# A change to a kernel

A Trainium2 kernel in raw Bass. Each change is traced through the code before it is run; then its result is given, and at the end why.

## The inputs

From the reference program:

~~~python
D_MODEL = 1024
BATCH = 1
SEQ = 1024
DEPTH = 2
DEC_BATCH = 1
DEC_SEQ = 32
PAST_LEN = 2048
CHUNK = 64
HEAD_DIM = 64
A_HEADS = 6
A_KV_HEADS = 2
A_GROUP = A_HEADS // A_KV_HEADS
WINDOW = 128
A_PAST_CHUNKS = WINDOW // CHUNK
B_HEADS = 5
B_PAST_CHUNKS = 8
B_REACH = B_PAST_CHUNKS * CHUNK
B_MAX_REL = 256
B_REL_SIZE = B_MAX_REL + CHUNK
C_HEADS = 5
C_QBLOCK = 128
FORGET_BIAS = 3.0
T5_BUCKETS = 32
T5_MAX_DIST = 128
D_FF = 4 * D_MODEL
ALPHA = (2 * DEPTH) ** 0.25
BETA = (8 * DEPTH) ** -0.25
LN_EPS = 1e-5
RMS_EPS = 1e-6
A_Q_W = A_HEADS * HEAD_DIM
A_KV_W = A_KV_HEADS * HEAD_DIM
B_W = B_HEADS * HEAD_DIM
C_W = C_HEADS * HEAD_DIM
IN_SIZES = (A_Q_W, A_KV_W, A_KV_W, B_W, B_W, B_W, C_W, C_W, C_W, C_HEADS)
IN_W = sum(IN_SIZES)
IN_SPLITS = tuple(sum(IN_SIZES[: i + 1]) for i in range(len(IN_SIZES) - 1))
kernel_name = "hybrid_streaming_encoder_step"
_drawn_inputs = setup_inputs
def setup_inputs(seed: int = 0) -> dict:
    key = jax.random.key(seed)
    ks = jax.random.split(key, 32)
    f32 = jnp.float32
    def nrm(k, shape, s=1.0):
        return s * jax.random.normal(k, shape, f32)
    la = min(WINDOW, PAST_LEN)
    lb = min(B_REACH, PAST_LEN)
    return {
        "x_prompt": nrm(ks[0], (BATCH, SEQ, D_MODEL)),
        "x_sample": nrm(ks[1], (DEC_BATCH, DEC_SEQ, D_MODEL)),
        "cache_a_k": nrm(ks[2], (DEPTH, DEC_BATCH, la, A_KV_HEADS, HEAD_DIM)),
        "cache_a_v": nrm(ks[3], (DEPTH, DEC_BATCH, la, A_KV_HEADS, HEAD_DIM)),
        "cache_b_k": nrm(ks[4], (DEPTH, DEC_BATCH, lb, B_HEADS, HEAD_DIM)),
        "cache_b_v": nrm(ks[5], (DEPTH, DEC_BATCH, lb, B_HEADS, HEAD_DIM)),
        "cache_c_k": nrm(ks[6], (DEPTH, DEC_BATCH, PAST_LEN, C_HEADS, HEAD_DIM)),
        "cache_c_v": nrm(ks[7], (DEPTH, DEC_BATCH, PAST_LEN, C_HEADS, HEAD_DIM)),
        "cache_c_lf": jax.nn.log_sigmoid(nrm(ks[8], (DEPTH, DEC_BATCH, PAST_LEN, C_HEADS)) + FORGET_BIAS),
        "c_prompt": nrm(ks[9], (BATCH, D_MODEL)),
        "c_sample": nrm(ks[10], (DEC_BATCH, D_MODEL)),
        "w_ada": nrm(ks[11], (DEPTH, D_MODEL, 6 * D_MODEL), D_MODEL ** -0.5),
        "b_ada": nrm(ks[12], (DEPTH, 6 * D_MODEL), 0.02),
        "w_in": nrm(ks[13], (DEPTH, D_MODEL, IN_W), D_MODEL ** -0.5),
        "a_sink": nrm(ks[14], (DEPTH, A_HEADS), 0.5),
        "t5_table": nrm(ks[15], (T5_BUCKETS, A_HEADS), 0.5),
        "b_rel": nrm(ks[16], (DEPTH, B_HEADS, B_REL_SIZE), 0.5),
        "b_f": FORGET_BIAS + nrm(ks[17], (DEPTH, C_HEADS), 0.5),
        "g_out": 1.0 + nrm(ks[18], (DEPTH, D_MODEL), 0.05),
        "w_out": nrm(ks[19], (DEPTH, D_MODEL, D_MODEL), BETA * D_MODEL ** -0.5),
        "ln1_g": 1.0 + nrm(ks[20], (DEPTH, D_MODEL), 0.05),
        "ln1_b": nrm(ks[21], (DEPTH, D_MODEL), 0.02),
        "w1": nrm(ks[22], (DEPTH, D_MODEL, D_FF), D_MODEL ** -0.5),
        "w2": nrm(ks[23], (DEPTH, D_FF, D_MODEL), BETA * D_FF ** -0.5),
        "ln2_g": 1.0 + nrm(ks[24], (DEPTH, D_MODEL), 0.05),
        "ln2_b": nrm(ks[25], (DEPTH, D_MODEL), 0.02),
    }
def setup_inputs(seed=0):
    import zlib
    import numpy as np
    out = dict(_drawn_inputs(seed))
    spreads = {}
    factors = {'cache_c_lf': 4.447, 'a_sink': 8.0, 'g_out': 3.925}
    for name, (base, spread) in spreads.items():
        noise = np.random.default_rng([zlib.crc32(name.encode()), seed]).standard_normal(out[name].shape)
        drawn = base * np.exp(spread * noise) if base else spread * noise
        out[name] = jnp.asarray(drawn.astype(out[name].dtype))
    for name, factor in factors.items():
        out[name] = (out[name] * factor).astype(out[name].dtype)
    return out
~~~

## The kernel

This version passes the check below. Parts that the changes do not touch are left out, as marked.

~~~python
import math
from contextlib import ExitStack
import numpy as np
import concourse.bass as bass
from concourse import mybir
F32 = mybir.dt.float32
F32R = mybir.dt.float32r
ALU = mybir.AluOpType
ACT = mybir.ActivationFunctionType
AX_X = mybir.AxisListType.X
P = 128
D = 1024
KT = D // P
DEPTH = 2
SEQ, DEC = 1024, 32
PAST = 2048
T = SEQ + DEC
NPT = SEQ // P
NTT = NPT + 1
NB = 352
HD = 64
AH, AKV, BH, CH = 6, 2, 5, 5
# ... lines 23 to 29 left out
FF = 4096
MLP_BLK = FF // 256
# ... lines 32 to 34 left out
ADA_B = 24
# ... lines 36 to 40 left out
VC = VF // V_CH
# ... lines 42 to 44 left out
def rows_of(t):
    return P if t < NPT else DEC
def build(nc, io):
# ... lines 48 to 53 left out
    scr_c = nc.dram_tensor("scr_condition", [2, D], F32, kind="Internal").ap()
# ... lines 55 to 65 left out
    def at(name, off, shape, dt=F32):
        assert sbase + off + size(shape) <= limit, (name, sbase + off + size(shape), limit)
        return nc.alloc_sbuf_tensor_at(name, shape, dt, offset=sbase + off)
    with ExitStack() as ctx:
# ... lines 70 to 76 left out
        ident = keep("ident", [P, P])
# ... lines 78 to 83 left out
        mods = keep("mods", [P, 48, 2])
# ... lines 85 to 92 left out
        rsb = keep("tile_rsqrt", [P, 5, 3 * NTT])
        mx = keep("row_max", [P, 4, 6])
        fig = at("row_figures", pos[0], [P, 7, NTT])
        nmx = keep("neg_max", [P, 2 * NPT])
        den = keep("denominator", [P, 2 * NPT])
        esk = keep("exp_sink", [P, 2 * NPT])
        rden = keep("inv_denominator", [P, 2 * NPT])
        W0 = pos[0]
        WB = 4 * VW
# ... lines 102 to 104 left out
        U0 = W0 + 6 * WB
        Q0 = U0 + 67584
        ada_w = [at(f"w_ada{s}", U0 + s * 8192, [P, CW]) for s in range(max(ADA_PE))]
        ada_a = [at(f"w_ada_a{s}", U0 + ADA_PE[0] * 8192 + s * 4096, [P, D]) for s in range(ADA_SLOTS)]
        c_rows = at("c_rows", Q0 + 8448, [P, 2, D])
# ... lines 110 to 117 stand in the diff
        wo_hi = w_hi + [at(f"w_out_hi{s}", Q0 + 8192 + 16384 * s, [P, CW], F32R) for s in range(2)]
        wo_lo = w_lo + [at(f"w_out_lo{s}", Q0 + 16384 + 16384 * s, [P, CW], F32R) for s in range(2)]
        x_all = at("row_tiles", Q0 + 40960, [P, NTT, D])
# ... lines 121 to 132 left out
        g_x, g_u, g_e, g_l = (at(f"gate_{n}", Z0 + 192 * i, [P, NTT, CH]) for i, n in enumerate("xuel"))
        turned = [at(f"turned_tile{s}", Q0 + 4096 * s, [P, SEQ]) for s in range(2)]
# ... lines 135 to 140 stand in the diff
        h_r = [at(f"h_relu{m}", H0 + 33792 + 4224 * m, [P, T]) for m in range(2)]
        v_hl = [at(f"v_parts{s}", U0 + 4096 * s, [P, NPT, 2, HD], F32R) for s in range(2)]
        A0 = U0 + 55296
# ... lines 144 to 174 left out
        sink_two = at("sink_of_two", Q0 + 75264, [2 * DEC, 3])
        psum = ctx.enter_context(nc.psum_tensor("psum", [P, 8, 512], F32))
        lin = [psum[:, 0:3, 0:NB], psum[:, 3:6, 0:NB]]
        wide = [psum[:, 2 * i:2 * i + 2, :].rearrange("p a b -> p (a b)") for i in range(4)]
        tr2 = [w.rearrange("p (b c) -> p b c", c=P) for w in wide]
        all_sems = []
        def S(name):
            s = sem(name)
            all_sems.append(s)
            return s
# ... lines 185 to 187 left out
        class Own:
            def __init__(self, eng, own):
                self.eng, self.own, self.count, self.last = eng, own, counts, None
            def did(self, ins, s=None):
                s = self.own if s is None else s
                ins.then_inc(s, 1)
                self.count[id(s)] = self.count.get(id(s), 0) + 1
                self.last = (s, self.count[id(s)])
            def settle(self):
                self.eng.wait_ge(*self.last)
# ... lines 198 to 204 left out
        ada_in = [sem(f"ada_loaded{s}") for s in range(ADA_SLOTS)]
# ... lines 206 to 213 stand in the diff
                ada_loads[s] += 1
                free = ada_begun + i - len(bufs) + 1 if i >= len(bufs) else 0
                plan.append((lw, m, bufs[s], ada_in[s], 16 * ada_loads[s], free))
# ... lines 217 to 219 left out
        def sp_conditions(sp, stage, l, first=0, last=None):
            for lw, m, buf, loaded, count, free in ada_tiles[stage, l][first:last]:
                if free:
                    sp.wait_ge(ada_used, free)
                sp.dma_start(buf[:], io["w_ada_t"][lw, m]).then_inc(loaded, 16)
        def conditions(own, plan, rows, products):
            for lw, m, buf, loaded, count, free in plan:
                own.eng.wait_ge(loaded, count)
                for c in range(2):
                    if own.last:
                        own.settle()
                    own.did(own.eng.tensor_tensor_reduce(products, buf[:], rows[:, c, :], 1.0, 0.0, ALU.mult, ALU.add,
                                                         mods[:, m, c:c + 1]))
                own.settle()
                own.eng.sem_inc(ada_used, 1)
        def add_bias(own, l, first, last, src, scales):
            for c in range(2):
                own.did(own.eng.tensor_tensor(mods[:, first:last, c], src[:, first:last, c], b_ada[:, l, first:last],
                                              ALU.add))
            if scales is not None:
                own.settle()
                own.did(own.eng.tensor_scalar(mods[:, scales:scales + 8, :], mods[:, scales:scales + 8, :], 1.0, None,
                                              ALU.add))
        raw_in = [S("weights_loaded0"), S("weights_loaded1")]
        raw_free, w_ready, w_used, pool_step = S("raw_free"), S("weights_split"), S("split_free"), S("pool_steps")
# ... lines 245 to 261 left out
        def sp_weights(sp, l, first, count):
            def load(n, s):
                sp.wait_ge(raw_free, n + 1)
                if width(n) == VW:
                    src = io["w_v"][l * V_CH + (n - K_CH)]
                elif isinstance(n, int) and n < K_CH:
                    src = io["w_all"][l * CHUNKS + n]
                else:
                    src = io["w_all"][l * CHUNKS + (n - V_CH)]
                sp.dma_start(raw[s][:, 0:width(n)], src).then_inc(raw_in[s], 16)
            if first < IN_CH:
                for n in range(first, first + count):
                    load(n, n % 2)
            else:
                pairs(sp, first, count, load)
# ... lines 277 to 304 left out
        def tile_stats(own, x, t, done=None):
# ... lines 306 to 313 left out
        def tile_roots(act, w, count, var_ready, log_done, root_ready):
# ... lines 315 to 317 left out
            act.activation(rsb[:, 2, 0:w], rsb[:, 1, 0:w], ACT.Exp, scale=-0.5).then_inc(root_ready, 1)
# ... lines 319 to 328 left out
        def tile_figures(own, eps, count, var_ready, root_ready, done):
            own.settle()
            own.did(own.eng.tensor_scalar(rsb[:, 0, 0:NTT], mvb[:, :, 1], eps, None, ALU.add), var_ready)
            refine_tiles(own, NTT, count, root_ready, None)
# ... lines 333 to 339 stand in the diff
            mm.then_inc(t_turned, 1)
# ... lines 341 to 348 stand in the diff
                    depth(k - 1)
        def turned_project(pe, use, n, s, done):
            def depth(k):
                if k == 0:
                    pe.wait_ge(w_ready, n + 1)
                for m in range(2):
                    c = 256 * k + P * m
                    for b in range(3):
                        for w, a in ((w_hi, u_hi), (w_lo, u_hi), (w_hi, u_lo)):
                            mm = pe.matmul(lin[m][:, b, :], w[s][:, c:c + P], a[:, k, b * NB:(b + 1) * NB],
                                           start=(k == 0 and w is w_hi and a is u_hi), stop=(k == KT - 1 and a is u_lo))
                    if k == KT - 1:
                        mm.then_inc(done, 1)
            turned_feed(pe, use, depth)
        def read_turned_rows(act, use, scale, shift, between=None):
# ... lines 364 to 375 left out
        def split_turned_rows(own, use, scale, shift):
# ... lines 377 to 394 left out
            for k in range(KT):
# ... lines 396 to 399 left out
                dve.tensor_tensor(lo, turned[k % 2][:], hi.bitcast(F32), ALU.subtract).then_inc(t_lo, 1)
        def turn(pe, dst, src, r, done):
            for k in range(KT):
                mm = pe.transpose(dst[:, k, 0:r], src[0:r, k * P:(k + 1) * P], ident[0:r, 0:r])
            mm.then_inc(done, 1)
        t_turned, t_read, t_lo = S("rows_turned"), S("turned_rows_read"), S("turned_rows_low")
        r_var, r_log, r_root, dve_step = S("rows_var"), S("rows_log"), S("rows_root"), S("dve_steps")
# ... lines 407 to 410 left out
                                              S("b_cache_rows_stored"))
# ... lines 412 to 418 stand in the diff
        d_kb, d_qb, d_pool, d_mask, d_sc, d_lg, d_nm, d_ex, d_es = (
# ... lines 420 to 426 left out
        e_kev = [S("e_cache_read_even"), S("e_cache_read_odd")]
        e_ldc, e_ldv = S("e_long_cache_loaded"), S("e_long_values_loaded")
        e_two = S("e_queries_of_two")
        e_bias = [S("e_bias0"), S("e_bias1")]
        e_sc, e_lg, e_nm, e_ex, e_es = S("e_scores"), S("e_logits"), S("e_negmax"), S("e_probs"), S("e_sink")
# ... lines 432 to 435 left out
        f_rms_act = S("f_normed_act")
        f_figures, f_rms_bc, f_sq = S("f_figures"), S("f_normed_bc"), S("f_squares")
        f_rms = S("f_normed")
        f_ln, f_gp, f_gate = S("f_ln_loaded"), S("f_gate_rows"), S("f_gate_read")
        f_var, f_root, f_fig, f_yn, f_x1, f_sum, f_xn = (S("f_variances"), S("f_roots"), S("f_row_figures"), S("f_sum_normed"),
                                                         S("f_x1"), S("f_second_sums"), S("f_x1_normed"))
# ... lines 442 to 448 stand in the diff
        i_read = S("i_turned_read")
        heads = []
        for h in range(AH):
            heads.append(("a", h, h % 3, h // 3, 0, HD * (h // 3), HD * h))
        for h in range(BH):
            heads.append(("b", h, 3 + h // 2, h % 2, 1 + h // 2, 128 + HD * h, 384 + HD * h))
# ... lines 455 to 461 stand in the diff
                r = rows_of(t)
                x = x_all[0:r, t, :]
                eng.tensor_scalar(x, x, rsb[0:r, 4, t:t + 1], rsb[0:r, 3, t:t + 1], ALU.mult, ALU.add).then_inc(done, 1)
        def norm_rows_act(act, tiles, done):
            for t in tiles:
                r = rows_of(t)
                x = x_all[0:r, t, :]
                act.activation(x, x, ACT.Identity, bias=rsb[0:r, 3, t:t + 1], scale=rsb[0:r, 4, t:t + 1]).then_inc(done, 1)
        def sp_chunks(sp, l):
            for s in range(ADA_PE[l]):
                sp.dma_start(ada_w[s][:], io["w_ada_k"][l, s]).then_inc(ada_ch[min(s, ADA_PE[0])], 16)
# ... lines 473 to 596 left out
        for l in range(DEPTH):
# ... lines 598 to 627 left out
            with nc.Block() as block:
                @block.sync
                def _(sp):
                    sp.dma_start(r_x[:], io["cache_lf_rows"][l]).then_inc(b_rld, 16)
                    for name, keep_rows in (("a", WIN - DEC), ("b", REACH - DEC)):
                        for kv in "kv":
                            sp.dma_start(io[f"s_{name}_{kv}"][l, 0, 0:keep_rows].rearrange("t h d -> t (h d)"),
                                         io[f"cache_{name}_{kv}"][l, 0, DEC:DEC + keep_rows].rearrange("t h d -> t (h d)"))\
                                .then_inc(b_out, 16)
                    if l > 0:
                        for c in range(2):
                            sp.dma_start(c_rows[:, c, :], scr_c[c:c + 1, :].broadcast_to([P, D])).then_inc(b_c, 16)
                    def store(kv, t, src, done):
                        r = rows_of(t)
                        for g, c0, w, row in cache_parts(t):
                            dst = io[("p_" if t < NPT else "s_") + f"{g}_{kv}"][l, 0, row:row + r]
                            sp.dma_start(dst.rearrange("t h d -> t (h d)"), src[0:r, c0:c0 + w]).then_inc(done, 16)
# ... lines 645 to 648 left out
                    if l == 0:
                        for h in range(AH):
                            sp.dma_start(scr_a[h:h + 1].rearrange("a (q n) -> a q n", n=EXT_A),
                                         row_a[h:h + 1, :].rearrange("a (q n) -> a q n", q=1).broadcast_to([1, P, EXT_A]))\
                                .then_inc(b_bias, 16)
                    for h in range(l * BH, (l + 1) * BH):
# ... lines 655 to 666 stand in the diff
# ... lines 667 to 674 left out
                    sp.dma_start(io["lf_rows"][l], f_lf[:]).then_inc(b_fout, 16)
# ... lines 676 to 747 left out
                def _(act):
# ... lines 749 to 775 left out
                    for j in range(NTT * V_CH):
# ... lines 777 to 780 left out
                        act.activation(v_tok[0:rows_of(t), t, n * VC:(n + 1) * VC], psum[0:rows_of(t), j % 6, 0:VC],
                                       ACT.Copy).then_inc(b_ev, 1)
                        if t >= 1:
                            sums(8 * n + 18 + t - 1, 8 * n + 18 + t)
                    for q in range(Q_TILES):
# ... lines 786 to 788 left out
                        if q == 0:
                            act.wait_ge(b_gdve, 5)
                            act.activation(g_e[:], g_u[:], ACT.Exp, scale=-1.0).then_inc(b_gact, 1)
# ... lines 792 to 794 left out
                            act.activation(g_u[:], g_l[:], ACT.Exp, scale=-1.0).then_inc(b_gact, 1)
                @block.vector
# ... lines 797 to 802 stand in the diff
                                                   ALU.mult, ALU.add))
                    dve.wait_ge(b_small, 1)
# ... lines 805 to 810 stand in the diff
                        if t >= 1:
                            dve.wait_ge(b_kout, stores_to(t))
                        for half in range(2):
# ... lines 814 to 819 stand in the diff
                    own.settle()
                    dve.wait_ge(b_ev, V_EV)
                    bias = b_f[:].rearrange("p (t h) -> p t h", t=1)
# ... lines 823 to 866 left out
            with nc.Block() as block:
# ... lines 868 to 1058 left out
                def _(dve):
# ... lines 1060 to 1117 left out
                    for k in range(LAST + 4):
# ... lines 1119 to 1121 left out
                            split_probs(k - 2)
# ... lines 1123 to 1133 stand in the diff
                return [(0, w + DEC)] if g != "c" else [(0, 1024), (1024, 1024), (w, DEC)]
# ... lines 1135 to 1147 left out
            KEY_BANK = (5, 7)
# ... lines 1149 to 1152 left out
            with nc.Block() as block:
# ... lines 1154 to 1188 left out
                def _(pe):
                    def turn_keys(g):
                        srcs = key_turns[g][1]
                        if g >= 2:
                            pe.wait_ge(e_kev[g % 2], g // 2)
                        r = srcs[0].shape[1]
                        for b, src in enumerate(srcs):
                            mm = pe.transpose(psum[0:r, KEY_BANK[g % 2], b * P:(b + 1) * P], src, ident[:])
                        mm.then_inc(e_ktr, 1)
# ... lines 1198 to 1222 left out
                    def turn_probs(n):
# ... lines 1224 to 1230 left out
                        pe.transpose(new_probs(n), lg_s[n % 2][0:r, nb * P:nb * P + DEC], ident[0:r, 0:r]).then_inc(e_tr, 1)
                    def attend(n):
# ... lines 1233 to 1237 left out
                        if n >= 1:
                            pe.wait_ge(e_out, sum(len(items_s[q][1]) for q in range(n)))
# ... lines 1240 to 1245 left out
                            .then_inc(e_pv, 1)
# ... lines 1247 to 1270 stand in the diff
                def _(act):
                    load_tables(act)
                    def keys_out(g):
                        dst, src = read_keys(g)
                        act.wait_ge(e_ktr, g + 1)
                        act.activation(dst, src, ACT.Copy).then_inc(e_kev[0], 1)
                    def probs(n):
# ... lines 1278 to 1282 left out
                            act.wait_ge(e_den, n - 3)
# ... lines 1284 to 1290 stand in the diff
                        if n >= 2:
                            act.wait_ge(e_pv, n - 1)
                        act.wait_ge(e_tr, n + 1)
                        act.activation(pt_s[n % 2][:, 0:nb, 0:r],
# ... lines 1295 to 1305 stand in the diff
                            read_turned(k - 1)
                @block.vector
                def _(dve):
                    own = Own(dve, dve_step)
                    def keys_out(g):
                        dst, src = read_keys(g)
                        dve.wait_ge(e_ktr, g + 1)
                        dve.tensor_copy(dst, src).then_inc(e_kev[1], 1)
                    def logits(n):
# ... lines 1315 to 1334 left out
                        top = mx[0:r, n % 4, 0:1]
                        if len(cs) > 1:
# ... lines 1337 to 1343 stand in the diff
                        r = rows_s(n)
# ... lines 1345 to 1351 stand in the diff
                        own.settle()
# ... lines 1353 to 1363 left out
                    for i in range(2):
# ... lines 1365 to 1375 stand in the diff
                            head_out(k - 2)
# ... lines 1377 to 1382 stand in the diff
                    for t in range(NTT):
# ... lines 1384 to 1416 stand in the diff
                    for t in range(NTT):
                        r = rows_of(t)
# ... lines 1419 to 1425 left out
                def _(pe):
                    def gate_rows(c, r, out):
                        for k in range(KT):
                            mm = pe.matmul(out[0:r, k * P:(k + 1) * P], mods[:, 16 + k, c:c + 1].broadcast_to([P, r]), ident[:],
                                           start=True, stop=True)
                        mm.then_inc(f_gp, 1)
                    def depth(t, k, half):
                        r = rows_of(t)
                        c = D * (k % 2) + 512 * half
                        for w, u in ((wo_hi, u_hi), (wo_lo, u_hi), (wo_hi, u_lo)):
                            mm = pe.matmul(bank_pair(t)[0:r, 512 * half:512 * half + 512], u[:, k, t * P:t * P + r],
                                           w[k // 2][:, c:c + 512], start=(k == 0 and w is wo_hi and u is u_hi),
# ... lines 1438 to 1446 stand in the diff
                        if k % 2 == 0:
                            pe.wait_ge(w_ready, IN_CH + k // 2 + 1)
                        for t in range(3):
                            for half in range(2):
# ... lines 1451 to 1457 stand in the diff
                        for half in range(2):
                            for k in range(KT):
                                mm = depth(t, k, half)
                        mm.then_inc(f_mm, 1)
                @block.scalar
                def _(act):
                    load_tables(act)
                    act.wait_ge(f_gp, 1)
                    act.activation(gate_p[:], wide[0], ACT.Copy).then_inc(f_gate, 1)
                    act.wait_ge(f_sq, 1)
                    for t in range(NTT):
# ... lines 1469 to 1472 left out
                        act.activation(junk_a[0:r, 0:w], x_all[0:r, t, 0:w], ACT.Square,
# ... lines 1474 to 1483 stand in the diff
                    act.activation(gate_s[:], wide[3][0:DEC, :], ACT.Copy).then_inc(f_gate, 1)
                    own = Own(act, act_step)
# ... lines 1486 to 1517 left out
                def _(dve):
# ... lines 1519 to 1531 left out
                    own.did(dve.tensor_scalar(squares[:, :, 0:1], squares[:, :, 0:1], 1.0 / GROUPS[0][1], RMS_EPS,
                                              ALU.mult, ALU.add))
                    own.settle()
# ... lines 1535 to 1555 stand in the diff
                        own.settle()
                        own.did(dve.scalar_tensor_tensor(x, x, ALPHA, out, ALU.mult, ALU.add), f_ev)
# ... lines 1558 to 1561 left out
                    def refine(t, count, minus_mean):
                        r = rows_of(t)
                        v, r0, shift, scale = (fig[0:r, i, t:t + 1] for i in (0, 2, 3, 4))
# ... lines 1565 to 1571 left out
                        if minus_mean is None:
                            ins = dve.scalar_tensor_tensor(shift, mvb[0:r, t, 0:1], -1.0, scale, ALU.mult, ALU.mult)
# ... lines 1574 to 1586 stand in the diff
                            t = k - 1
                            r = rows_of(t)
                            dve.wait_ge(f_sum, t + 1)
# ... lines 1590 to 1607 stand in the diff
                def _(sp):
                    sp_weights(sp, l, UP0 + 1, 1)
# ... lines 1610 to 1647 left out
                def _(act):
# ... lines 1649 to 1652 left out
                    def up(i, s, n, g, par, first):
                        for m in range(2):
# ... lines 1655 to 1661 left out
                            act.activation(h_hi[par][:, m, :], h_r[m][:], ACT.Copy).then_inc(h_hid, 1)
                    mlp(act, up, lambda *a: None)
                @block.vector
                def _(dve):
                    def square(i, m, first):
                        dve.wait_ge(h_ev[m], 2 if first else 5 * i - 2)
                        dve.tensor_tensor(h_r[m][:], h_r[m][:], h_r[m][:], ALU.mult).then_inc(h_sqd, 1)
# ... lines 1669 to 1671 left out
                    def down(i, s, n, g, par, last):
                        for m in range(KT):
                            dve.wait_ge(h_mm, g + (m + 1))
                            if m == KT - 1:
# ... lines 1676 to 1688 stand in the diff
                def _(sp):
                    sp.dma_start(ln_g[:], io["ln2_g"][bass.ds(l, 1), :].broadcast_to([P, D])).then_inc(i_ln, 16)
                    sp.dma_start(ln_b[:], io["ln2_b"][bass.ds(l, 1), :].broadcast_to([P, D])).then_inc(i_ln, 16)
                    for t in range(NTT):
                        r = rows_of(t)
                        sp.dma_start(x_all[0:r, t, :], scr_x1[t * P:t * P + r, :]).then_inc(row_x[t], 16)
                    if l + 1 < DEPTH:
                        sp_chunks(sp, l + 1)
                    for t in range(NTT):
                        r = rows_of(t)
                        sp.wait_ge(i_y[t % 2], t // 2 + 1)
                        sp.dma_start(x_rows(l + 1, t), x_all[0:r, t, :]).then_inc(f_st[t % 2], 16)
# ... lines 1701 to 1822 left out
    io, ins = {}, {}
# ... lines 1824 to 1826 left out
        io[name] = nc.dram_tensor(f"in_{name}", a.shape, mybir.dt.from_np(a.dtype), kind="ExternalInput").ap()
    for name, shape in _OUT_SHAPES.items():
        io[name] = nc.dram_tensor(f"out_{name}", shape, F32, kind="ExternalOutput").ap()
# ... lines 1830 to 1836 left out
~~~

## The check

Each version is built for the chip and then run in the instruction-level simulator with its race detector on. The run must end, and the outputs must be finite and agree with the reference within bounds. A version can fail by a data race, a semaphore race, a deadlock, NaN or inf, wrong values, a read of memory that it has not written, or a refusal by the build. The simulator fills memory that was never written with NaN and refuses most reads of bytes that still belong to an earlier tile. The race detector takes semaphore waits and drains, with what follows from them, as order. Queue order serves between TensorE's matmuls and transposes, except in the row-tile case below; on another engine it does not order a compute instruction's write after an earlier compute instruction's read, whatever the distance. It also counts as data races, when nothing orders them, two engines on one PSUM bank and 32-partition quadrant, reads included; two matmuls from different row tiles of one tiling mode into one bank and quadrant; and two Pool instructions in which different Q7 cores both read or both write the same 16 partitions, the cores being counted from each operand's start partition. A wait on an engine's compute instruction covers its earlier compute instructions. Most reads of SBUF or PSUM bytes last written under another tensor's name are refused, padding included.

## Change 1, to the kernel above

~~~diff
--- before.py
+++ after.py
@@ -110,8 +110,8 @@
         ada_junk = at("ada_products", Q0 + 16640, [P, D])
         ada_b = [at(f"w_ada_b{s}", Q0 + 16640 + s * 4096, [P, D]) for s in range(2)]
         ada_prod = [at(f"ada_products{s}", Q0 + 24832 + s * 4096, [P, D]) for s in range(2)]
-        c_rows_f = at("c_rows_f", Q0, [P, 2, D])
-        ada_f = [at(f"w_ada_f{s}", W0 + s * 4096, [P, D]) for s in range(2)]
+        ada_v = [at("w_ada_v", Q0, [P, D])]
+        ada_junk_v = at("ada_products_v", Q0 + 4096, [P, D])
         row_junk = at("row_products", W0 + WB, [P, D])
         gate_s = at("gate_sample", W0 + WB + 4096, [DEC, D])
         gate_p = at("gate_prompt", Q0 + 86016, [P, D])
@@ -135,6 +135,8 @@
         acc = at("acc_t", Q0 + 7168, [P, KT, T])
         ln_g = at("ln_gain", Q0 + 77824, [P, D])
         ln_b = at("ln_bias", Q0 + 81920, [P, D])
+        scaled_ident = [at(f"scaled_ident{g}", o, [P, NPT, P])
+                        for g, o in enumerate((U0 + 63360, Q0 + 77824, Q0 + 81920))]
         H0 = Q0 + 42240
         h_hi = [at(f"h_hi{s}", H0 + s * 16896, [P, 2, T], F32R) for s in range(2)]
         h_lo = [at(f"h_lo{s}", H0 + s * 16896 + 8448, [P, 2, T], F32R) for s in range(2)]
@@ -206,8 +208,8 @@
         ada_used, pro_c, pro_c_out = sem("ada_used"), sem("pro_condition"), sem("pro_condition_stored")
         ada_tiles, ada_total, ada_loads, ada_begun = {}, {}, [0] * ADA_SLOTS, 0
         for stage, l, tiles, bufs in (("A", 0, [(0, m) for m in range(2 * ADA_PE[0], 16)], ada_a),
-                                      ("F", 0, [(0, m) for m in range(16 + ADA_B, 48)], ada_f),
-                                      ("F", 1, [(1, m) for m in range(16 + ADA_B, 48)], ada_f)):
+                                      ("B", 0, [(0, m) for m in range(16 + ADA_B, 48)], ada_v),
+                                      ("B", 1, [(1, m) for m in range(16 + ADA_B, 48)], ada_v)):
             plan = []
             for i, (lw, m) in enumerate(tiles):
                 s = i % len(bufs)
@@ -333,7 +335,7 @@
             own.settle()
             own.did(own.eng.scalar_tensor_tensor(rsb[:, 3, 0:NTT], mvb[:, :, 0], -1.0, rsb[:, 4, 0:NTT],
                                                  ALU.mult, ALU.mult), done)
-        def turned_feed(pe, use, depth):
+        def turned_feed(pe, use, depth, turn_tiles=None):
             base = (KT + 1) * use
             for k in range(KT):
                 mm = pe.transpose(psum[:, 6, k * DEC:(k + 1) * DEC], x_all[0:DEC, NPT, k * P:(k + 1) * P], ident[0:DEC, 0:DEC])
@@ -341,8 +343,11 @@
             for k in range(KT + 1):
                 if k < KT:
                     pe.wait_ge(t_read, base + k + 1)
-                    for t in range(NPT):
-                        mm = pe.transpose(wide[3][:, t * P:(t + 1) * P], x_all[:, t, k * P:(k + 1) * P], ident[:])
+                    if turn_tiles is None:
+                        for t in range(NPT):
+                            mm = pe.transpose(wide[3][:, t * P:(t + 1) * P], x_all[:, t, k * P:(k + 1) * P], ident[:])
+                    else:
+                        mm = turn_tiles(k)
                     mm.then_inc(t_turned, 1)
                 if k >= 1:
                     pe.wait_ge(t_lo, base + k + 1)
@@ -412,7 +417,7 @@
         b_rld, b_rout, b_fout, b_small = S("b_cache_loaded"), S("b_cache_stored"), S("b_gates_stored"), S("b_small_matmuls")
         b_dve, b_gdve, b_gact, b_rows = S("b_dve"), S("b_gates_dve"), S("b_gates_act"), S("b_gate_rows")
         b_adl, b_prod, b_sum = [S("b_ada_loaded0"), S("b_ada_loaded1")], S("b_ada_products"), S("b_ada_sums")
-        b_c, f_c = S("b_condition_loaded"), S("f_condition_loaded")
+        b_c = S("b_condition_loaded")
         d_vh = S("d_v_parts")
         b_bias = S("b_bias_rows_repeated")
         d_bias, d_ost = ([S(f"d_{n}{s}") for s in range(2)] for n in ("bias_loaded", "o_stored"))
@@ -442,7 +447,6 @@
         f_st = [S("rows_stored_even"), S("rows_stored_odd")]
         act_step, pool_row = S("act_steps"), S("pool_rows")
         h_mm, h_ev = S("h_tile_done"), [S("h_tile_read0"), S("h_tile_read1")]
-        h_zero = S("h_zeroed")
         h_sqd, h_hid, h_rdy = S("h_squared"), S("h_high"), S("h_ready")
         i_ln, i_back, i_shift = S("i_ln_loaded"), S("i_turned"), S("i_shift")
         i_yn, i_gain, i_y = S("i_normed"), S("i_gained"), [S("i_rows_even"), S("i_rows_odd")]
@@ -455,7 +459,6 @@
         for h in range(CH):
             heads.append(("c", h, (704 + HD * h) // P, (h + 1) % 2, (448 + HD * h) // P, 448 + HD * h, 704 + HD * h))
         GROUPS = ((0, 384), (384, 320), (704, 320))
-        RMS_POOL, RMS_ACT = (0, 1, 2, 3, 4), (5, 6, 7, 8)
         NORM_DVE, NORM_ACT, NORM_POOL = (0, 3, 5, 8), (1, 4, 6), (2, 7)
         def norm_rows(eng, tiles, done):
             for t in tiles:
@@ -655,12 +658,19 @@
                         sp.dma_start(scr_b[h:h + 1].rearrange("a (q n) -> a q n", n=EXT_B),
                                      row_b[h:h + 1, :].rearrange("a (q n) -> a q n", q=1).broadcast_to([1, P, EXT_B]))\
                             .then_inc(b_bias, 16)
+                    sp.wait_ge(t_lo, KT + 1)
+                    sp_conditions(sp, "B", l, 0, 1)
                     sp.wait_ge(b_dve, R_STEPS)
                     sp.dma_start(scr_r[:, :], r_o[:]).then_inc(b_rout, 16)
-                    sp_weights(sp, l, 4, 2)
+                    sp_conditions(sp, "B", l, 1, 3)
+                    sp_weights(sp, l, 4, 1)
+                    sp_conditions(sp, "B", l, 3, 4)
+                    sp_weights(sp, l, 5, 1)
                     for t in range(3):
+                        sp_conditions(sp, "B", l, t + 4, t + 5)
                         store_k(t)
                     sp_weights(sp, l, 6, 1)
+                    sp_conditions(sp, "B", l, 7, 8)
                     for t in range(3, 6):
                         store_k(t)
                     sp_weights(sp, l, 7, 1)
@@ -797,6 +807,7 @@
                 def _(dve):
                     own = Own(dve, dve_step)
                     split_turned_rows(own, 0, 8, 0)
+                    plan_v = ada_tiles["B", l]
                     own = Own(dve, b_dve)
                     dve.wait_ge(b_rld, 16)
                     own.did(dve.tensor_tensor_scan(r_y[:, ::-1], one[:].broadcast_to([CROWS, P]), r_x[:, ::-1], 0.0,
@@ -805,6 +816,10 @@
                     own.did(dve.tensor_copy(r_o[:, P - 1:P], psum[0:CROWS, 7, 0:1]))
                     own.settle()
                     own.did(dve.tensor_scalar(r_o[:, 0:P - 1], r_y[:, 1:P], r_o[:, P - 1:P], None, ALU.add))
+                    own = Own(dve, dve_step)
+                    if l > 0:
+                        dve.wait_ge(b_c, 32)
+                    conditions(own, plan_v[0:3], c_rows, ada_junk_v[:])
                     dve.wait_ge(b_rout, 16)
                     for t in range(NTT):
                         r = rows_of(t)
@@ -814,6 +829,10 @@
                             dve.wait_ge(b_kt, 2 * t + half + 1)
                             dve.tensor_copy(k_st[0:r, 384 * half:384 * half + 384], psum[0:r, 6 + half, 0:384])\
                                 .then_inc(b_kev, 1)
+                        if t < 5:
+                            conditions(own, plan_v[t + 3:t + 4], c_rows, ada_junk_v[:])
+                    own.settle()
+                    add_bias(own, l, 16 + ADA_B, 48, mods, None)
                     own = Own(dve, b_gdve)
                     dve.wait_ge(b_kout, stored_k)
                     own.did(dve.memset(g_x[:], 0.0))
@@ -1123,11 +1142,10 @@
                         if k >= 4:
                             head_out(k - 4)
             cache_w = {"a": WIN, "b": REACH, "c": PAST}
-            items_s = [("a", (h, h + 3)) for h in range(3)] + [("b", (AH, AH + 1)), ("b", (AH + 2, AH + 3)), ("b", (AH + 4,)),
-                                                              ("c", (AH + BH,)), ("c", (AH + BH + 1, AH + BH + 2)),
-                                                              ("c", (AH + BH + 3, AH + BH + 4))]
+            items_s = [("c", (AH + BH,)), ("c", (AH + BH + 1, AH + BH + 2)), ("c", (AH + BH + 3, AH + BH + 4)),
+                       ("b", (AH, AH + 1)), ("b", (AH + 2, AH + 3)), ("b", (AH + 4,))] + [("a", (h, h + 3)) for h in range(3)]
             NI = len(items_s)
-            FIRST_C = 6
+            FIRST_A = 6
             def chunks(n):
                 g = items_s[n][0]
                 w = cache_w[g]
@@ -1247,24 +1265,20 @@
                     pe.wait_ge(e_ld, 64)
                     for g in range(4):
                         turn_keys(g)
-                    pe.wait_ge(e_kev[0], 2)
-                    pe.wait_ge(e_kev[1], 2)
-                    pe.wait_ge(e_two, 1)
                     pe.wait_ge(e_ldc, 16)
                     pe.wait_ge(e_zero, 1)
+                    for g in range(4, NKT):
+                        turn_keys(g)
+                    pe.wait_ge(e_two, 1)
+                    pe.wait_ge(e_kev[0], NKT // 2)
+                    pe.wait_ge(e_kev[1], NKT // 2)
                     for k in range(NI + 2):
-                        if k == FIRST_C:
-                            pe.wait_ge(e_kev[0], NKT // 2)
-                            pe.wait_ge(e_kev[1], NKT // 2)
                         if k < NI:
                             scores(k)
-                        if k < FIRST_C:
-                            turn_keys(4 + 2 * k)
-                            turn_keys(5 + 2 * k)
                         if 1 <= k <= NI:
                             turn_probs(k - 1)
                         if k >= 2:
-                            if k - 2 == FIRST_C:
+                            if k == 2:
                                 pe.wait_ge(e_ldv, 16)
                             attend(k - 2)
                 @block.scalar
@@ -1284,7 +1298,7 @@
                         act.activation(lg_s[n % 2][0:r, 0:w], lg_s[n % 2][0:r, 0:w], ACT.Exp, bias=nmx[0:r, c],
                                        accum_out=den[0:r, c]).then_inc(e_ex, 1)
                         if g == "a":
-                            act.activation(esk[0:r, c], sink_two[0:r, n:n + 1], ACT.Exp, bias=nmx[0:r, c]).then_inc(e_es, 1)
+                            act.activation(esk[0:r, c], sink_two[0:r, n - FIRST_A:n - FIRST_A + 1], ACT.Exp, bias=nmx[0:r, c]).then_inc(e_es, 1)
                     def read_turned(n):
                         r, nb = rows_s(n), cache_w[items_s[n][0]] // P
                         new = psum[0:DEC, 7, 0:r] if nb == 16 else psum[0:DEC, 4, nb * 64:nb * 64 + r]
@@ -1295,11 +1309,9 @@
                                        wide[2][:, 0:nb * 64].rearrange("p (b c) -> p b c", c=64)[:, :, 0:r],
                                        ACT.Copy).then_inc(e_ev, 1)
                         act.activation(pt_s[n % 2][0:DEC, 16, 0:r], new, ACT.Copy).then_inc(e_ev, 1)
-                    keys_out(0)
-                    keys_out(2)
+                    for g in range(0, NKT, 2):
+                        keys_out(g)
                     for k in range(NI + 1):
-                        if k < FIRST_C:
-                            keys_out(4 + 2 * k)
                         if k < NI:
                             probs(k)
                         if k >= 1:
@@ -1337,7 +1349,7 @@
                             own.did(dve.tensor_reduce(mx[0:r, n % 4, 5:6], mx[0:r, n % 4, 0:len(cs)], AX_X, ALU.max))
                             own.settle()
                             top = mx[0:r, n % 4, 5:6]
-                        own.did(dve.tensor_scalar(nmx[0:r, n % 4:n % 4 + 1], top, sink_two[0:r, n:n + 1] if g == "a" else top,
+                        own.did(dve.tensor_scalar(nmx[0:r, n % 4:n % 4 + 1], top, sink_two[0:r, n - FIRST_A:n - FIRST_A + 1] if g == "a" else top,
                                                   -1.0, ALU.max, ALU.mult), e_nm)
                     def head_out(n):
                         g, two = items_s[n]
@@ -1345,7 +1357,7 @@
                         c = slice(n % 4, n % 4 + 1)
                         dve.wait_ge(e_ex, n + 1)
                         if g == "a":
-                            dve.wait_ge(e_es, n + 1)
+                            dve.wait_ge(e_es, n - FIRST_A + 1)
                             own.did(dve.tensor_tensor(den[0:r, c], den[0:r, c], esk[0:r, c], ALU.add))
                             own.settle()
                         own.did(dve.reciprocal(rden[0:r, c], den[0:r, c]), e_den)
@@ -1365,11 +1377,9 @@
                         own.did(dve.tensor_copy(sink_two[DEC * i:DEC * i + DEC, :], sink[DEC * i:DEC * i + DEC, 3 * i:3 * i + 3]))
                     own.settle()
                     dve.sem_inc(e_two, 1)
-                    keys_out(1)
-                    keys_out(3)
+                    for g in range(1, NKT, 2):
+                        keys_out(g)
                     for k in range(NI + 2):
-                        if k < FIRST_C:
-                            keys_out(5 + 2 * k)
                         if k < NI:
                             logits(k)
                         if k >= 2:
@@ -1377,6 +1387,9 @@
             UP0 = IN_CH + OUT_CH
             def bank_pair(t):
                 return wide[t % 3]
+            ident_rows = ident[:].rearrange("p (t c) -> p t c", t=1).broadcast_to([P, NPT, P])
+            def figure_columns(g, n):
+                return rsb[:, 4, 0:3 * NPT].rearrange("p (t g) -> p t g", g=3)[:, :, g:g + 1].broadcast_to([P, NPT, n])
             with nc.Block() as block:
                 @block.sync
                 def _(sp):
@@ -1384,33 +1397,23 @@
                         r = rows_of(t)
                         sp.dma_start(x_all[0:r, t, :], scr_o[t * P:t * P + r, :]).then_inc(row_x[t], 16)
                     sp_weights(sp, l, IN_CH + 2, OUT_CH - 2)
-                    sp.dma_start(ln_g[:], io["ln1_g"][bass.ds(l, 1), :].broadcast_to([P, D])).then_inc(f_ln, 16)
-                    sp.dma_start(ln_b[:], io["ln1_b"][bass.ds(l, 1), :].broadcast_to([P, D])).then_inc(f_ln, 16)
                     sp.wait_ge(t_turned, 2 * (KT + 1))
                     for t in range(NTT):
                         r = rows_of(t)
                         sp.dma_start(x_all[0:r, t, :], x_rows(l, t)).then_inc(row_x[t], 16)
-                    sp.wait_ge(t_lo, 2 * (KT + 1))
-                    sp.wait_ge(raw_free, UP0 + 2)
-                    sp.wait_ge(pro_c_out, 32)
-                    for c in range(2):
-                        sp.dma_start(c_rows_f[:, c, :], scr_c[c:c + 1, :].broadcast_to([P, D])).then_inc(f_c, 16)
-                    sp_conditions(sp, "F", l, 0, 2)
+                        if t == 2:
+                            sp.dma_start(ln_g[:], io["ln1_g"][bass.ds(l, 1), :].broadcast_to([P, D])).then_inc(f_ln, 16)
+                            sp.dma_start(ln_b[:], io["ln1_b"][bass.ds(l, 1), :].broadcast_to([P, D])).then_inc(f_ln, 16)
+                    sp_weights(sp, l, UP0, 1)
                     for t in range(NTT):
-                        sp_conditions(sp, "F", l, t + 2, t + 3)
                         r = rows_of(t)
                         sp.wait_ge(f_x1, t + 1)
                         sp.dma_start(scr_x1[t * P:t * P + r, :], x_all[0:r, t, :]).then_inc(f_st[t % 2], 16)
-                    sp.wait_ge(ada_used, ada_total["F", l])
-                    sp_weights(sp, l, UP0, 1)
                 @block.gpsimd
                 def _(pool):
                     own = Own(pool, pool_row)
                     pool.wait_ge(f_figures, 1)
-                    for t in RMS_POOL:
-                        r, w = rows_of(t), GROUPS[0][1]
-                        x = x_all[0:r, t, 0:w]
-                        pool.tensor_scalar(x, x, rsb[0:r, 4, 3 * t:3 * t + 1], None, ALU.mult).then_inc(f_rms, 1)
+                    pool.tensor_tensor(scaled_ident[2][:], ident_rows, figure_columns(2, P), ALU.mult).then_inc(f_rms, 1)
                     for j in (2, 3):
                         pool_split(pool, IN_CH + j, (IN_CH + j) % 2, wo_hi[j], wo_lo[j])
                     pool.wait_ge(f_ln, 32)
@@ -1438,9 +1441,21 @@
                                            stop=(k == KT - 1 and u is u_lo))
                         return mm
                     gate_rows(0, P, wide[0])
-                    pe.wait_ge(f_rms, len(RMS_POOL))
-                    pe.wait_ge(f_rms_act, len(RMS_ACT))
-                    pe.wait_ge(f_rms_bc, 2 * NTT)
+                    pe.wait_ge(f_rms_act, len(GROUPS))
+                    def turn_scaled(k):
+                        if k in (0, 3):
+                            pe.wait_ge(f_rms_bc, 1 + k // 3)
+                        if k == 5:
+                            pe.wait_ge(f_rms_bc, 4)
+                        if k == 6:
+                            pe.wait_ge(f_rms, 1)
+                        for t in range(NPT):
+                            out, x = wide[3][:, t * P:(t + 1) * P], x_all[:, t, k * P:(k + 1) * P]
+                            if k == 5:
+                                mm = pe.transpose(out, x, ident[:])
+                            else:
+                                mm = pe.matmul(out, x, scaled_ident[k // 3][:, t, :], start=True, stop=True)
+                        return mm
                     def first_three(k):
                         if k == 0:
                             pe.wait_ge(f_gate, 1)
@@ -1451,7 +1466,7 @@
                                 mm = depth(t, k, half)
                             if k == KT - 1:
                                 mm.then_inc(f_mm, 1)
-                    turned_feed(pe, 1, first_three)
+                    turned_feed(pe, 1, first_three, turn_scaled)
                     gate_rows(1, DEC, wide[3])
                     for t in range(3, NTT):
                         pe.wait_ge(f_ev, t - 2)
@@ -1474,10 +1489,9 @@
                                        accum_out=rsb[0:r, 0, 3 * t:3 * t + 1]).then_inc(f_sq, 1)
                     tile_roots(act, 3 * NTT, 2, r_var, r_log, r_root)
                     act.wait_ge(f_figures, 1)
-                    for t in RMS_ACT:
-                        r, w = rows_of(t), GROUPS[0][1]
-                        x = x_all[0:r, t, 0:w]
-                        act.activation(x, x, ACT.Copy, scale=rsb[0:r, 4, 3 * t:3 * t + 1]).then_inc(f_rms_act, 1)
+                    for g, (c0, w) in enumerate(GROUPS):
+                        x = x_all[0:DEC, NPT, c0:c0 + w]
+                        act.activation(x, x, ACT.Copy, scale=rsb[0:DEC, 4, 3 * NPT + g:3 * NPT + g + 1]).then_inc(f_rms_act, 1)
                     read_turned_rows(act, 1, g_out, None)
                     act.wait_ge(f_gp, 2)
                     act.wait_ge(raw_free, UP0 + 2)
@@ -1535,21 +1549,20 @@
                     own.did(dve.tensor_scalar(squares[:, :, 1:3], squares[:, :, 1:3], 1.0 / GROUPS[1][1], RMS_EPS,
                                               ALU.mult, ALU.add), r_var)
                     refine_tiles(own, 3 * NTT, 2, r_root, f_figures)
-                    def rms(t):
-                        for g, (c0, w) in tuple(enumerate(GROUPS))[1:]:
-                            r = rows_of(t)
-                            x = x_all[0:r, t, c0:c0 + w]
-                            own.did(dve.tensor_scalar(x, x, rsb[0:r, 4, 3 * t + g:3 * t + g + 1], None, ALU.mult), f_rms_bc)
                     own.settle()
-                    for t in range(NTT):
-                        rms(t)
+                    for g in range(2):
+                        own.did(dve.tensor_tensor(scaled_ident[g][:], ident_rows, figure_columns(g, P), ALU.mult), f_rms_bc)
+                    for g, c0 in ((1, 640), (2, 704)):
+                        x = x_all[:, 0:NPT, c0:c0 + HD]
+                        own.did(dve.tensor_tensor(x, x, figure_columns(g, HD), ALU.mult), f_rms_bc)
                     own.settle()
                     split_turned_rows(own, 1, g_out, None)
-                    dve.wait_ge(f_gate, 2)
                     def sum_rows(t):
                         r = rows_of(t)
                         out, x = bank_pair(t)[0:r, :], x_all[0:r, t, :]
                         gate = gate_p[:] if t < NPT else gate_s[:]
+                        if t == NPT:
+                            dve.wait_ge(f_gate, 2)
                         dve.wait_ge(f_mm, t + 1)
                         dve.wait_ge(row_x[t], 16 * (3 * l + 3))
                         own.did(dve.tensor_tensor(out, out, gate, ALU.mult))
@@ -1574,13 +1587,10 @@
                         else:
                             ins = dve.tensor_tensor(shift, minus_mean, scale, ALU.mult)
                         own.did(ins, f_fig)
-                    plan = ada_tiles["F", l]
-                    dve.wait_ge(f_c, 32)
                     for k in range(NTT + 1):
                         if k < NTT:
                             sum_rows(k)
                             refine(k, 2 * k + 1 - (k > 0), None)
-                            conditions(own, plan[k:k + 1], c_rows_f, wide[3])
                             if k == NTT - 1:
                                 dve.sem_inc(w_used, OUT_CH)
                         if k >= 1:
@@ -1590,18 +1600,16 @@
                             own.did(dve.tensor_scalar(fig[0:r, 0, t:t + 1], fig[0:r, 0, t:t + 1], 1.0 / D, LN_EPS,
                                                       ALU.mult, ALU.add), f_var)
                             refine(t, 2 * k + (k < NTT), fig[0:r, 6, t:t + 1])
-                    own.settle()
-                    add_bias(own, l, 16 + ADA_B, 48, mods, None)
             LASTN = UP0 + 2 * MLP_BLK - 1
             def mlp(eng, up, down):
                 up(0, UP0 % 2, UP0, 0, 0, True)
-                def step(i, par, first=False):
+                def step(i, par):
                     up(i, (UP0 + 1) % 2, 2 * i + (UP0 - 1), 10 * i - 8, par, False)
                     down(i - 1, UP0 % 2, 2 * i + UP0, 10 * i - 6, 1 - par, False)
+                step(1, 1)
                 with eng.Fori(0, (MLP_BLK - 2) // 2) as j:
                     for r in range(2):
-                        step(2 * j + (r + 1), (r + 1) % 2)
-                step(MLP_BLK - 1, (MLP_BLK - 1) % 2)
+                        step(2 * j + (r + 2), r)
                 down(MLP_BLK - 1, LASTN % 2, LASTN, 10 * MLP_BLK - 8, (MLP_BLK - 1) % 2, True)
             with nc.Block() as block:
                 @block.sync
@@ -1676,13 +1684,14 @@
                                 dve.sem_inc(w_used, 1)
                             for b0, b1, c0, c1, c in ((0, 2, 0, NB, 0), (2, 3, 0, SEQ - 2 * NB, 0), (2, 3, SEQ - 2 * NB, NB, 1)):
                                 a = acc[:, m, b0 * NB + c0:(b1 - 1) * NB + c1].rearrange("p (b c) -> p b c", b=b1 - b0)
-                                ins = dve.scalar_tensor_tensor(a, lin[m % 2][:, b0:b1, c0:c1], mods[:, 40 + m, c:c + 1], a,
-                                                               ALU.mult, ALU.add)
+                                y = lin[m % 2][:, b0:b1, c0:c1]
+                                if isinstance(i, int) and i == 0:
+                                    ins = dve.tensor_scalar(a, y, mods[:, 40 + m, c:c + 1], None, ALU.mult)
+                                else:
+                                    ins = dve.scalar_tensor_tensor(a, y, mods[:, 40 + m, c:c + 1], a, ALU.mult, ALU.add)
                             ins.then_inc(h_ev[m % 2], 1)
                     split_turned_rows(Own(dve, dve_step), 2, 32, 24)
                     dve.wait_ge(t_lo, 3 * (KT + 1))
-                    dve.memset(acc[:], 0.0).then_inc(h_zero, 1)
-                    dve.wait_ge(h_zero, 1)
                     mlp(dve, up, down)
             with nc.Block() as block:
                 @block.sync
~~~

### Trace

**Step 1. Hunks in order.**
- Buffers: `c_rows_f` and `ada_f` go. `ada_v` (Q0..+4096) and `ada_junk_v` (Q0+4096..+8192) come, and three 4096-byte `scaled_ident` tiles.
- Ada plan: stage "F" (two buffers) becomes "B" (one buffer).
- `turned_feed` gains `turn_tiles`; `f_c`, `h_zero`, `RMS_POOL` and `RMS_ACT` go.
- Block B: SP loads 8 ada tiles; DVE reduces them and adds the bias to `mods[40:48]`.
- Decode attention: items run c, b, a; all keys are turned first; sink indices shift by `FIRST_A`.
- F: the RMS scale moves into PE matmuls against scaled identities; the ln loads and the UP0 load move; the `f_gate` 2 wait moves; `pro_c_out` wait goes.
- MLP: `step(1, 1)` is peeled, block 0 writes `acc`, the memset goes.

**Step 2. Ada tile counts.** There are 48 − 40 = 8 tiles. SP slices 0:1, 1:3, 3:4, then 4, 5, 6 in the loop, then 7:8, which makes 8. DVE takes 0:3, then `t + 3` for t = 0..4, which is 3..7. With one buffer, tile i ≥ 1 waits `ada_used` ≥ `ada_begun + i`, so one load is in flight on `ada_in[0]` at a time. No intermediate count is shared.

**Step 3. Can SP and DVE block each other in B?** Tiles 1 and 2 wait for DVE's tiles 0 and 1, which DVE does before `wait_ge(b_rout, 16)`. The `scr_r` store is issued before tile 1. Tile 3 waits for tile 2, before any k row. Tile 4 waits for tile 3, which follows the k rows of t = 0; those need no store. Then `store_k(0)` is issued, DVE's t = 1 passes `b_kout`, and tile 4 is already loaded. Tiles 5 and 6 repeat this at t = 1 and 2. Tile 7 comes after weight 6 and waits for tile 6, used at t = 3 after store 2. At t = 4 DVE needs store 3, issued after tile 7. Weights 4 to 6 stay ahead of the same stores as before. No cycle is visible.

**Step 4. Does `ada_v` hit `turned`?** `turned` occupies Q0..+8192. SP waits `t_lo` ≥ KT + 1, the last subtract's increment, before tile 0. DVE's first write of `ada_junk_v` follows its wait on that load, so it inherits the order. Later products are separated by `own.settle()`. `c_rows` starts at Q0+8448, past both. DVE waits `b_c` 32 for l > 0. Other tenants of Q0 during B are in left-out lines.

**Step 5. `mods[40:48]`.** After the loop `own.settle()` precedes `add_bias`. The readers are MLP `down` on DVE, blocks later. Columns 16..39 stay with the other route, so the ranges are disjoint.

**Step 6. The removed `sp.wait_ge(pro_c_out, 32)`.** In layer 1, B reads `scr_c` with no printed wait, and F of layer 0 used to give one. Is the DRAM read now unordered against the prologue store? The store is in left-out lines. There is indirect evidence of another wait. `wo_hi[2]` is at Q0+8192, over `c_rows`, and Pool writes it before old SP could pass `raw_free` UP0 + 2, hence before the old wait. If `c_rows` is the store's source, that overwrite already had to be ordered after the store by something else; if `c_rows` was loaded back from `scr_c`, the prologue waited too. A third source is possible, so this remains a risk and not a finding.

**Step 7. Placement of `scaled_ident`.** `u_hi` and `u_lo` at 8·1056·4 = 33792 bytes each would fill U0..Q0. Tile 0 at U0+63360 would then be `u_lo[:, 7, 0:1024]`, ending at U0+67456, so the 32 decode columns split first are spared. Row 7 is overwritten only after `t_turned` for k = 7, whose PE order follows the k = 0..2 reads. Tiles 1 and 2 are `ln_g` and `ln_b`; their DMAs now come after `t_turned` ≥ 2(KT+1), when every PE read is complete. `gate_p` starts at Q0+86016, just past.

**Step 8. Is the scaled turn right?** Matmul gives x.T @ diag(fig), so column j is row j times its figure. `figure_columns` reads index 3t + g, the old index. Groups start at 0, 384 and 704: k = 0..2 use g0, 3..4 use g1, 6..7 use g2. k = 5 (640..767) mixes, and DVE scales 640:704 by g1 and 704:768 by g2 in place, then a plain transpose. Waits: `f_rms_bc` 1, 2 and 4, and `f_rms` 1 for Pool's tile. The decode rows are scaled by ACT in three groups and `f_rms_act` 3 is waited before their transposes. Operands are fp32 SBUF, and each matmul starts and stops itself, so cleared bits in wide[3] harm nothing.

**Step 9. In-place hazards there.** Squares by ACT precede `r_root`, and DVE's figures follow, so DVE's writes of x follow ACT's reads. DVE settles before producing and before splitting. PE touches 640..767 of tiles 0..7 only after count 4.

**Step 10. `f_gate`.** For t < 8 DVE reads `gate_p` after `f_mm`, and PE passed `f_gate` 1 in `first_three`. At t = 8 DVE waits 2 for `gate_s`. wide[3] is no longer used for products.

**Step 11. UP0 load earlier.** `gate_s` and `row_junk` lie at W0+WB, and ACT waits `raw_free` UP0 + 2 for that slot, the one of UP0 + 1; H loads UP0 + 1. So UP0 appears to take the slot at W0, which `ada_f` has vacated. The load keeps its own `raw_free` wait.

**Step 12. Decode attention.** Old turns ran to 5 + 2·5 = 15, so NKT = 16. Now PE turns 0..15, each g ≥ 2 waiting `e_kev[g % 2]` ≥ g // 2; ACT drains the evens and DVE the odds in the same order. `e_two` is signalled before DVE's first key. Both halves are waited at 8 before scores, so banks 5 and 7 are free for c. `e_ldv` is waited at `attend(0)`. The sinks use n − 6 = 0..2 and `e_es` 1..3. `attend` counts `items_s` itself. The score bank waits are in left-out lines.

**Step 13. MLP.** `step(1, 1)`, then j = 0..6 with i = 2j + r + 2 gives 2..15, parity r. The last `down` is block 15, parity 1. Block 0 reaches `down` as integer 0 from `step(1, 1)` and writes `acc` for all eight m over 704 + 320 + 32 = 1056 columns, so nothing unwritten is read. Block 1's read follows through PE's `h_mm`, as between any two blocks. The `t_lo` wait still guards `turned`'s overlap with `acc` from Q0+7168.

**Step 14. Weighing.** No printed line shows a fault. The riskiest access is layer 1's `scr_c` read after `pro_c_out` lost its F wait; the overlap of `wo_hi[2]` with `c_rows` argues for an earlier wait, though no printed line proves it. Next are the unseen score bank waits under the new item order. The forecast is a pass, with a data race as the alternative.

Verdict before the run: it passes the check (chance of passing: 66 in 100).

### Result

The version failed with a semaphore race.

~~~text
SemaphoreRace: The program ends on core 0 but no engine of the core is ordered after these semaphore increments. Wait for each on core 0 before the program ends (a plain Pool drain also waits for Pool's own DMAs):
  semaphore $134 pro_condition_stored: SP (I-229) (incremented it to 16), SP (I-230) (incremented it to 32)
~~~

## Trying a fix

The message says that the program ends with no engine ordered after SP's I-229 and I-230, which raise `pro_condition_stored` to 16 and 32. That semaphore is `pro_c_out`. The change deleted F's `sp.wait_ge(pro_c_out, 32)` together with the `c_rows_f` loads, and no wait in the printed lines takes its place. Two increments of 16 make exactly the 32 that the wait counted. Step 6 feared a missing order for the read of `scr_c`; the report names only the increments. The repair has to wait for 32 after both DMAs. Layer 1's B, before its `scr_c` reads, would also do. F before `sp_weights(sp, l, UP0, 1)` is chosen because it keeps the old order also for whatever follows layer 0's F.

~~~diff
--- before.py
+++ after.py
@@ -1405,4 +1405,5 @@
                             sp.dma_start(ln_g[:], io["ln1_g"][bass.ds(l, 1), :].broadcast_to([P, D])).then_inc(f_ln, 16)
                             sp.dma_start(ln_b[:], io["ln1_b"][bass.ds(l, 1), :].broadcast_to([P, D])).then_inc(f_ln, 16)
+                    sp.wait_ge(pro_c_out, 32)
                     sp_weights(sp, l, UP0, 1)
                     for t in range(NTT):
~~~

SP waits for both completions in layer 0, so both increments are ordered before the end, and layer 1's reads of `scr_c` come later on SP. The earlier version held the same count in both layers, so neither a reset nor a deadlock is expected. The message names no other semaphore, though the end check may have come before a comparison of values. A pass is the likelier outcome. Chance of passing: 87 in 100.

The patched version passed the check.

The pass confirms that the deleted wait alone covered the two increments. The patch cures the fault; it was not run on a chip. It keeps the whole change except that one deletion, and gives up only SP's freedom to issue the UP0 load and what follows it on SP before the count is full. In layer 1 the same wait adds nothing. The wait could also stand in layer 1's B, under `if l > 0:`, before the loads from `scr_c`.

## Why change 1 failed

Every DMA increment needs an engine ordered after it before the program ends; that rule comes from the message. Before the change, F's wait for 32 on SP supplied it, and also came before layer 1's loads from `scr_c`. The lines that issue the two DMAs are left out; by the semaphore's name the increments likely belong to the stores into `scr_c`. A stale read of `scr_c` on a chip is unlikely with most of a layer between.

The trace in hindsight. Step 6 found the place, "The removed `sp.wait_ge(pro_c_out, 32)`", but called it "a risk and not a finding". It took the overlap of `wo_hi[2]` with `c_rows` as indirect evidence of another wait, while granting that a third source is possible. That evidence was too weak, and the result shows that no other wait covered both increments.

The step asked only whether the read of `scr_c` was ordered, never whether `pro_c_out` still had a waiter. In the printed code the name occurs only in its declaration and in the deleted wait, and no hunk adds another. Step 14 then ranked a data race as the alternative to a pass, where a DMA increment that no engine is ordered after when the program ends is a semaphore race. If the increments are those of the stores into `scr_c`, the patched version also puts back the wait ahead of the read that step 6 feared for.

To carry over. When a change deletes a wait along with the load it guarded, search for every other wait on that semaphore: if its DMA increments stay, some engine must still be ordered after all of them before the program ends, such as by a wait for the full count or, for Pool's own DMAs, by a plain Pool drain, and check that any moved reader of the stored data is still ordered after the stores.
